# A change to a kernel

A Trainium2 kernel in Tile. Each change is traced through the code before it is run; then its result is given, and at the end why.

## The inputs

From the reference program:

~~~python
D_MODEL = 2048
BATCH = 1
SEQ = 256
DEPTH = 1
N_META = 16
EPS = 1e-6
HEAD_DIM = 64
N_Q_HEADS = 16
N_KV_HEADS = 2
GROUP = N_Q_HEADS // N_KV_HEADS
WINDOW = 128
BLOCK = 128
Q_DIM = N_Q_HEADS * HEAD_DIM
KV_DIM = N_KV_HEADS * HEAD_DIM
LRU_WIDTH = 1024
LRU_BLOCKS = 16
LRU_BW = LRU_WIDTH // LRU_BLOCKS
CONV_W = 4
LRU_C = 8.0
IN_DIM = Q_DIM + 2 * KV_DIM + 2 * LRU_WIDTH
MIX_DIM = Q_DIM + LRU_WIDTH
PEER_HEADS = 8
N_KEYS = 128
N_EXPERTS = N_KEYS * N_KEYS
PEER_TOPK = 16
PEER_DK = 256
PEER_DK_HALF = PEER_DK // 2
PEER_CHUNK = 128
kernel_name = "hymba_swa_rglru_peer_block"
_drawn_inputs = setup_inputs
def setup_inputs(seed: int = 0) -> dict:
    key = jax.random.key(seed)
    ks = jax.random.split(key, 24)
    f32 = jnp.float32
    def nrm(k, shape, scale):
        return jax.random.normal(k, shape, f32) * scale
    def gain(k, shape):
        return 1.0 + 0.02 * jax.random.normal(k, shape, f32)
    u_a = jax.random.uniform(ks[10], (DEPTH, LRU_WIDTH), f32, 0.9, 0.999)
    sig_l = u_a ** (1.0 / LRU_C)
    lru_lambda = jnp.log(sig_l) - jnp.log1p(-sig_l)
    return {
        "x": jax.random.normal(ks[0], (BATCH, SEQ, D_MODEL), f32),
        "meta_tokens": nrm(ks[1], (N_META, D_MODEL), 1.0),
        "norm_mix_g": gain(ks[2], (DEPTH, D_MODEL)),
        "w_in": nrm(ks[3], (DEPTH, D_MODEL, IN_DIM), D_MODEL ** -0.5),
        "b_in": nrm(ks[4], (DEPTH, IN_DIM), 0.02),
        "sinks": nrm(ks[5], (DEPTH, N_Q_HEADS), 0.5),
        "conv_w": nrm(ks[6], (DEPTH, CONV_W, LRU_WIDTH), CONV_W ** -0.5),
        "conv_b": nrm(ks[7], (DEPTH, LRU_WIDTH), 0.02),
        "w_r": nrm(ks[8], (DEPTH, LRU_BLOCKS, LRU_BW, LRU_BW), LRU_BW ** -0.5),
        "b_r": nrm(ks[9], (DEPTH, LRU_BLOCKS, LRU_BW), 0.02),
        "w_i": nrm(ks[11], (DEPTH, LRU_BLOCKS, LRU_BW, LRU_BW), LRU_BW ** -0.5),
        "b_i": nrm(ks[12], (DEPTH, LRU_BLOCKS, LRU_BW), 0.02),
        "lru_lambda": lru_lambda,
        "gn_attn_g": gain(ks[13], (DEPTH, Q_DIM)),
        "gn_lru_g": gain(ks[14], (DEPTH, LRU_WIDTH)),
        "w_out": nrm(ks[15], (DEPTH, MIX_DIM, D_MODEL), MIX_DIM ** -0.5),
        "norm_ffn_g": gain(ks[16], (DEPTH, D_MODEL)),
        "peer_wq": nrm(ks[17], (DEPTH, D_MODEL, PEER_HEADS * PEER_DK), D_MODEL ** -0.5),
        "peer_sub_keys": nrm(ks[18], (DEPTH, PEER_HEADS, 2, N_KEYS, PEER_DK_HALF), PEER_DK_HALF ** -0.5),
        "peer_u": nrm(ks[19], (DEPTH, N_EXPERTS, D_MODEL), D_MODEL ** -0.5),
        "peer_v": nrm(ks[20], (DEPTH, N_EXPERTS, D_MODEL), 0.5),
        "final_norm_g": gain(ks[21], (D_MODEL,)),
    }
def setup_inputs(seed=0):
    import zlib
    import numpy as np
    out = dict(_drawn_inputs(seed))
    spreads = {}
    factors = {'sinks': 7.096, 'b_r': 5.897, 'b_i': 4.55, 'final_norm_g': 2.764}
    for name, (base, spread) in spreads.items():
        noise = np.random.default_rng([zlib.crc32(name.encode()), seed]).standard_normal(out[name].shape)
        drawn = base * np.exp(spread * noise) if base else spread * noise
        out[name] = __import__('jax').numpy.asarray(drawn.astype(out[name].dtype))
    for name, factor in factors.items():
        out[name] = (out[name] * factor).astype(out[name].dtype)
    return out
~~~

## The kernel

This version passes the check below. Parts that the changes do not touch are left out, as marked.

~~~python
from contextlib import ExitStack
import concourse.bass as bass
import concourse.tile as tile
from concourse import mybir
from concourse.masks import make_identity
from concourse._compat import with_exitstack
F32 = mybir.dt.float32
F32R = mybir.dt.float32r
I32 = mybir.dt.int32
U32 = mybir.dt.uint32
AF = mybir.ActivationFunctionType
ALU = mybir.AluOpType
AX = mybir.AxisListType
PSUM = bass.MemoryType.PSUM
DRAM = bass.MemoryType.DRAM
D = 2048
KD = 16
NM = 16
S = 256
T = NM + S
EPS = 1e-6
NEG = -1e30
LOW = -3.0e38
NKEY = 128
NH = 8
TOPK = 16
G1, G2, CW, CB, BR, BI, LAM, GNR, GNA, BIN = 0, 16, 32, 64, 72, 80, 88, 96, 104, 112
NPAR = 138
XB, KB_, VB, QB, GB = 0, 8, 9, 10, 18
NBS = [16, 8, 5, 4, 3, 2, 2, 2]
OFFS = [0, 16, 24, 29, 33, 36, 38, 40]
NCAND = 50
# ... lines 33 to 39 stand in the diff
    V, SC, PE, GP = nc.vector, nc.scalar, nc.tensor, nc.gpsimd
    cst = ctx.enter_context(tc.tile_pool(name="cst", bufs=1))
    st = ctx.enter_context(tc.tile_pool(name="st", bufs=4))
    dr = ctx.enter_context(tc.tile_pool(name="dr", bufs=1, space=DRAM))
    h2_d = dr.tile([128, KD, S], F32, name="h2_d")
# ... lines 45 to 51 stand in the diff
    epsc = cst.tile([128, 1], F32, name="epsc")
    c8 = cst.tile([128, 8], F32, name="c8")
    rs2c = cst.tile([128, 2], F32, name="rs2c")
    sinks = cst.tile([128, 16], F32, name="sinks")
    def pcol(base, i):
        return par[:, base + i:base + i + 1]
    def bcast(ap, shape):
# ... lines 59 to 64 stand in the diff
    def at(slot, fn):
        later.setdefault(slot, []).append(fn)
    def load(src):
        raw = st.tile([128, 1024], F32, tag="raw", name="raw", bufs=3)
        nc.sync.dma_start(raw, src)
        return raw
    def split(raw):
        out = []
# ... lines 73 to 81 stand in the diff
        for k in range(8):
            hi, lo = parts[k // 4]
            c = slice(128 * (k % 4), 128 * (k % 4) + 128)
            PE.matmul(acc, hi[:, c], xh[:, k0 + k, :], start=first and k == 0, stop=False)
            PE.matmul(acc, hi[:, c], xl[:, k0 + k, :], start=False, stop=False)
            PE.matmul(acc, lo[:, c], xh[:, k0 + k, :], start=False, stop=last and k == 7)
    def acc_tile():
        return ps.tile([128, 512], F32, tag="acc", name="acc", bufs=4)
# ... lines 90 to 104 stand in the diff
        p = aux_tile()
        PE.matmul(p[:, :n], ones, ssq, start=True, stop=True)
        sd = pool.tile([128, T], F32, tag="sd", name="sd", bufs=1)
        SC.activation(sd[:, :n], p[:, :n], AF.Sqrt, bias=epsc, scale=1.0 / width)
        V.reciprocal(dst, sd[:, :n])
    f2x, f1x, f0x = ExitStack(), ExitStack(), ExitStack()
    f2 = f2x.enter_context(tc.tile_pool(name="f2", bufs=1))
    f1 = f1x.enter_context(tc.tile_pool(name="f1", bufs=1))
    f0 = f0x.enter_context(tc.tile_pool(name="f0", bufs=1))
    hT = f2.tile([128, KD, T], F32, tag="t3", name="hT")
    xgh = f0.tile([128, KD, T], F32R, name="xgh")
    xgl = f0.tile([128, KD, T], F32R, name="xgl")
    rstd1 = f0.tile([128, T], F32, name="rstd1")
    rstd2 = f2.tile([128, S], F32, name="rstd2")
    ss2 = f2.tile([128, S], F32, name="ss2")
    ssA = f1.tile([128, S], F32, name="ssA")
    ssL = f1.tile([128, S], F32, name="ssL")
    rsA = f1.tile([128, S], F32, name="rsA")
    rsL = f1.tile([128, S], F32, name="rsL")
    masks = f1.tile([128, T], F32, name="masks")
    mask0 = f1.tile([128, NM + 128], F32, name="mask0")
    bd = f1.tile([128, 2, 8, 128], F32, tag="mah", name="bd")
    kT = f1.tile([128, T], F32, name="kT")
    vT = f1.tile([128, T], F32, name="vT")
    vz = f1.tile([128, 3, 2, 128], F32, name="vz")
    xp = f1.tile([128, 2, T + 3], F32, name="xp")
    mLh = f1.tile([128, 8, S], F32R, name="mLh")
    mLl = f1.tile([128, 8, S], F32R, name="mLl")
    mAl = f1.tile([128, 8, S], F32R, name="mAl")
    t1 = f2.tile([128, 2, 8, T], F32, tag="t1", name="lru1")
# ... lines 135 to 146 stand in the diff
        nc.sync.dma_start(hT[:, 12:16, :], hT_d[:, 12:16, :])
    def xg(k):
        SC.activation(xgh[:, k, :], hT[:, k, :], AF.Copy, scale=pcol(G1, k))
# ... lines 150 to 156 stand in the diff
        GP.memset(xp, 0.0)
        GP.memset(bd, 0.0)
        for i, wd in enumerate((wr_d, wi_d)):
            for e in range(2):
                GP.dma_start(bd[64 * e:64 * e + 64, i, :, 64 * e:64 * e + 64],
                             wd[:, e].rearrange("b c d -> c b d"))
        GP.memset(vz, 0.0)
        GP.memset(masks, 0.0)
        GP.affine_select(out=masks[:, NM:NM + 128], in_=masks[:, NM:NM + 128], pattern=[[1, 128]],
                         compare_op=ALU.is_ge, fill=NEG, base=-1, channel_multiplier=-1)
        GP.affine_select(out=masks[:, NM + 128:], in_=masks[:, NM + 128:], pattern=[[-1, 128]],
# ... lines 168 to 184 stand in the diff
        V.scalar_tensor_tensor(sp[1], lam, -1.0, lam, ALU.mult, ALU.max)
        SC.activation(sp[1], sp[1], AF.Exp, scale=-1.0)
        V.tensor_scalar(sp[2], sp[1], 2.0, None, ALU.add)
        V.reciprocal(sp[2], sp[2])
        V.tensor_tensor(sp[1], sp[1], sp[2], ALU.mult)
        V.tensor_tensor(sp[2], sp[1], sp[1], ALU.mult)
        V.tensor_scalar(sp[3], sp[2], 1.0 / 17, 1.0 / 15, ALU.mult, ALU.add)
        for d in (13, 11, 9, 7, 5, 3, 1):
            V.tensor_tensor(sp[3], sp[3], sp[2], ALU.mult)
            V.tensor_scalar(sp[3], sp[3], 1.0 / d, None, ALU.add)
        V.tensor_tensor(sp[3], sp[3], sp[1], ALU.mult)
        V.scalar_tensor_tensor(sp[3], sp[3], 2.0, sp[0], ALU.mult, ALU.add)
        V.tensor_scalar(c8, sp[3], -8.0, None, ALU.mult)
# ... lines 198 to 204 stand in the diff
            x = xp[:, b % 2, :]
            evict(acc, XB + b, 0, x[:, 3:])
            c = tC[:, b, :]
            V.tensor_scalar(c, x[:, 0:T], pcol(CW, b), pcol(CB, b), ALU.mult, ALU.add)
            for tap in range(1, 4):
                V.scalar_tensor_tensor(c, x[:, tap:tap + T], pcol(CW, tap * 8 + b), c, ALU.mult, ALU.add)
        return post
    def lru_gates(b):
# ... lines 213 to 227 stand in the diff
    CH = [(0, NM), (NM, 128), (NM + 128, 128)]
    def v_rows():
        for c, (o, n) in enumerate(CH):
            p = aux_tile()
            PE.transpose(p[:n, :128], vT[:, o:o + n], ident)
            for e in range(2):
# ... lines 234 to 238 left out
    def q_post(j):
        def post(acc):
            qTs[j] = f1.tile([128, S], F32, tag="q", name="q", bufs=3)
            evict(acc, QB + j, NM, qTs[j])
        return post
    def scores(j, tb):
        nk = NM + 128 * (tb + 1)
        mk = masks if tb else mask0
        q = qTs[j]
        s = f1.tile([128, 2, T + 1], F32, tag="s", name="s", bufs=3)
        nm = f1.tile([128, 4], F32, tag="nm", name="nm", bufs=3)
        for e in range(2):
            p = aux_tile()
            PE.matmul(p[:, :nk], q[64 * e:64 * e + 64, tb * 128:tb * 128 + 128],
                      kT[64 * e:64 * e + 64, :nk], start=True, stop=True)
# ... lines 254 to 261 stand in the diff
        sTs[j, tb] = s
    def turn(j, tb):
        s = sTs.pop((j, tb))
        out = []
        for e in range(2):
            p = aux_tile()
            for c, (o, n) in enumerate(CH[:tb + 2]):
                PE.transpose(p[:n, c * 128:c * 128 + 128], s[:, e, o:o + n], ident)
            pT = f1.tile([128, 3, 128], F32, tag="pT", name="pT", bufs=4)
            V.tensor_copy(pT[:NM, 0, :], p[:NM, 0:128])
            SC.activation(pT[:, 1:tb + 2, :], p[:, 128:128 * (tb + 2)].rearrange("p (c t) -> p c t", t=128), AF.Copy)
            out.append(pT)
        pTs[j, tb] = out
    def weigh(j, tb):
        pT = pTs.pop((j, tb))
        po = aux_tile()
        for e in range(2):
            for c, (o, n) in enumerate(CH[:tb + 2]):
                PE.matmul(po[:, :128], vz[:n, c, e, :], pT[e][:n, c, :], start=(e == 0 and c == 0), stop=(e == 1 and c == tb + 1))
        if tb == 0:
            oTs[j] = f1.tile([128, S], F32, tag="o", name="o", bufs=2)
        V.tensor_copy(oTs[j][:, tb * 128:tb * 128 + 128], po[:, :128])
# ... lines 284 to 290 stand in the diff
            SC.activation(sq, o, AF.Square)
            GP.tensor_tensor(ss, ss, sq, ALU.add)
        SC.activation(mh[:, j, :], o, AF.Copy, scale=pcol(gb, j))
# ... lines 294 to 329 stand in the diff
            if n == 0:
                f0x.close()
                box["f3x"] = ExitStack()
# ... lines 333 to 355 stand in the diff
            if n == 0:
                SC.activation(ss2, h2T[:, n, :], AF.Square)
            else:
                sq = box["f3"].tile([128, S], F32, tag="sq2", name="sq2")
                SC.activation(sq, h2T[:, n, :], AF.Square)
                GP.tensor_tensor(ss2, ss2, sq, ALU.add)
            if n % 4 == 3:
                GP.dma_start(h2_d[:, n - 3:n + 1, :], h2T[:, n - 3:n + 1, :])
# ... lines 364 to 370 stand in the diff
    for n in range(NLEAD, KD):
        add(wout_d[n, 1], out_first(n))
        add(wout_d[n, 0], out_second(n))
    def open_wq():
        box["f3x"].close()
        f1x.close()
        xx = box["xx"] = ExitStack()
        xpool = box["xpool"] = xx.enter_context(tc.tile_pool(name="xpool", bufs=1, side="right"))
# ... lines 379 to 385 stand in the diff
        box["top"] = rp.tile([128, 2, 16, 16], F32, name="top")
        box["tix"] = rp.tile([128, 2, 16, 16], U32, name="tix")
        box["f4x"] = ExitStack()
        f4 = box["f4"] = box["f4x"].enter_context(tc.tile_pool(name="f4", bufs=2))
        box["sk"] = f4.tile([128, 16, NKEY], F32, name="skT", bufs=1)
        GP.dma_start(box["sk"], sk_d)
    def norm2():
        rstd_row(ss2, S, D, rstd2, box["f4"])
        p = aux_tile()
        for tb in range(2):
            PE.matmul(p[:, tb:tb + 1], ss2[:, tb * 128:tb * 128 + 128], ones[:, 0:1], start=True, stop=True)
        SC.activation(rs2c, p[:, 0:2], AF.Sqrt, bias=epsc, scale=1.0 / D)
        V.reciprocal(rs2c, rs2c)
    def xnorm(k):
        tm = box["f4"].tile([128, S], F32, tag="xn", name="xn")
        xh, xl = box["x"]
        V.scalar_tensor_tensor(tm, box["h2T"][:, k, :], pcol(G2, k), rstd2, ALU.mult, ALU.mult)
        SC.activation(xh[:, k, :], tm, AF.Copy)
        V.tensor_tensor(xl[:, k, :], tm, xh[:, k, :].bitcast(F32), ALU.subtract)
    def top_scores(tb, hp):
        s = box["s"][:, tb, hp, :]
        for r in range(2):
            m = box["top"][:, tb, hp, 8 * r:8 * r + 8]
            V.max(out=m, in_=s)
            V.max_index(out=box["tix"][:, tb, hp, 8 * r:8 * r + 8], in_max=m, in_values=s)
            if r == 0:
                V.match_replace(out=s, in_to_replace=m, in_values=s, imm_value=LOW)
    def key_scores(hp):
        q = box.pop(("q", hp))
        p = aux_tile()
        for tb in range(2):
            PE.matmul(p[:, tb * 128:tb * 128 + 128], q[:, tb * 128:tb * 128 + 128], box["sk"][:, hp, :], start=True, stop=True)
        SC.activation(box["s"][:, :, hp, :], p[:, :256].rearrange("p (b k) -> p b k", k=128), AF.Copy)
        for tb in range(2):
            box["tops"].append((tb, hp))
    def wq_post(hp):
        def post(acc):
            q = box["f4"].tile([128, S], F32, tag="q", name="q")
            SC.activation(q, acc, AF.Copy)
            box["q", hp] = q
        return post
# ... lines 427 to 433 stand in the diff
    at(wq0, norm2)
    for hp in range(16):
        s_ = add_block(wq_d[hp], xr_src, S, wq_post(hp))
# ... lines 437 to 450 stand in the diff
        ecan = rp.tile([128, NH, NCAND], F32, name="ecan")
        best = rp.tile([128, NH, 16], F32, name="best")
        pos = rp.tile([128, NH, 16], U32, name="pos")
        posf = rp.tile([128, NH, 16], F32, name="posf")
        es = rp.tile([128, NH, 16], F32, name="es")
# ... lines 456 to 459 left out
        for tb in range(2):
            V.tensor_copy(ixf, tix[:, tb])
            xv = ixf.rearrange("p (h q) k -> p h q k", q=2)[:, :, 0, :]
            V.tensor_scalar(xv, xv, 128.0, None, ALU.mult)
            yield 400
            for src, dst in ((top[:, tb], cand), (ixf, ecan)):
                sv = src.rearrange("p (h q) k -> p h q k", q=2)
                a_, b_ = sv[:, :, 0, :], sv[:, :, 1, :]
                for a in range(8):
                    nb = NBS[a]
                    V.tensor_tensor(dst[:, :, OFFS[a]:OFFS[a] + nb], b_[:, :, 0:nb],
                                    bcast(a_[:, :, a:a + 1], [128, NH, nb]), ALU.add)
                V.tensor_tensor(dst[:, :, 42:50], a_[:, :, 8:16], bcast(b_[:, :, 0:1], [128, NH, 8]), ALU.add)
# ... lines 473 to 483 left out
            for h in range(NH):
# ... lines 485 to 487 left out
                V.tensor_tensor(eq, eq, bcast(ecan[:, h, None, :], [128, 16, NCAND]), ALU.mult)
                yield 900
                V.tensor_reduce(out=es[:, h, :], in_=eq, axis=AX.X, op=ALU.add)
                yield 900
            V.tensor_copy(zs, best[:, :, 0])
            V.tensor_tensor(best, best, bcast(zs[:, :, None], [128, NH, 16]), ALU.subtract)
            SC.activation(best, best, AF.Exp, scale=rs2c[:, tb:tb + 1])
# ... lines 495 to 500 left out
            V.tensor_reduce(out=zs, in_=best, axis=AX.X, op=ALU.add)
            V.reciprocal(zs, zs)
            V.tensor_tensor(best, best, bcast(zs[:, :, None], [128, NH, 16]), ALU.mult)
            yield 400
            p = aux_tile()
            for i, src in enumerate((es, posf, best)):
                PE.transpose(p[:, i * 128:i * 128 + 128], src.rearrange("p h k -> p (h k)"), ident)
# ... lines 508 to 515 stand in the diff
        box["wbx"] = ExitStack()
        wpb = box["wbx"].enter_context(tc.tile_pool(name="wpb", bufs=1, side="right"))
# ... lines 518 to 524 stand in the diff
        for t0 in range(0, S + 2, 2):
            if prev is not None:
                oa, ob, tt = prev
# ... lines 528 to 546 stand in the diff
                pc = p.rearrange("p t c -> p c t")
                for w, lo, hi in ((box["wA"], 0, C_A), (box["wB"], C_A, NKEY)):
                    m = min(max(k, lo), hi)
                    if m > lo:
                        d = w[:, :m - lo, q0:q0 + 4]
                        V.tensor_tensor(d, d, pc[:, lo:m, :], ALU.mult)
                    if m < hi:
                        SC.activation(w[:, m - lo:, q0:q0 + 4], pc[:, m:hi, :], AF.Copy)
                state["t"] = q0 + 4
# ... lines 556 to 561 stand in the diff
                try:
                    state["budget"] -= next(box["r"])
                except StopIteration:
                    to_gates()
                    box["gg"] = gates()
# ... lines 567 to 569 left out
    def wslot(c):
        return box["wA"][:, c, :] if c < C_A else box["wB"][:, c - C_A, :]
    def open_a():
        box["f4x"].close()
        f2x.close()
        box["wax"] = ExitStack()
        wpa = box["wax"].enter_context(tc.tile_pool(name="wpa", bufs=1))
        box["wA"] = wpa.tile([128, C_A, S], F32, name="wA")
        box["pax"] = ExitStack()
        box["pa"] = box["pax"].enter_context(tc.tile_pool(name="pa", bufs=2))
        box["r"] = routing()
    def a_post(c):
        def post(acc):
            if c == C_A - 1 and not state["gates"]:
                for _ in box["r"]:
                    pass
                to_gates()
                box["gg"] = gates()
            w = wslot(c)
            t = state["t"]
            if t > 0:
                tm = box["pa"].tile([128, S], F32, tag="ht", name="ht")
                SC.activation(tm[:, :t], acc[:, :t], AF.Gelu_apprx_tanh)
                if t < S:
                    SC.activation(w[:, t:], acc[:, t:], AF.Gelu_apprx_tanh)
                V.tensor_tensor(w[:, :t], w[:, :t], tm[:, :t], ALU.mult)
            else:
                SC.activation(w, acc, AF.Gelu_apprx_tanh)
            state["c"] = c + 1
        return post
    x_src = lambda: box["x"]
    a0 = len(items)
    at(a0, open_a)
    for c in range(NKEY):
        s_ = add_block(u_d[c], x_src, S, a_post(c))
        at(s_ - 1, lambda: pump(PUMP))
        at(s_, lambda: pump(PUMP))
    def close_a():
        for _ in box["gg"]:
            pass
        box["pax"].close()
        ps_x.close()
        box["bx"] = ExitStack()
        pob = box["bx"].enter_context(tc.tile_pool(name="pob", bufs=1, space=PSUM, reuse_waits="tile"))
        pb = box["pb"] = box["bx"].enter_context(tc.tile_pool(name="pb", bufs=2))
        box["o"] = [[pob.tile([128, 512], F32, name=f"oacc{tb}_{q}") for q in range(4)] for tb in range(2)]
        box["hring"] = box["xpool"].tile([128, 2, 2, S], F32R, tag="xh", name="hring")
        fin = box["fin"] = box["xpool"].tile([128, 8, 512], F32, tag="xl", name="fin")
        GP.dma_start(fin[:, 0:4, :], bass.AP(tensor=fg_d.tensor, offset=fg_d.offset, ap=[[0, 128], [512, 4], [1, 512]]))
        idr = box["idr"] = pb.tile([128, 128], F32R, name="idr", bufs=1)
        V.tensor_copy(idr, ident)
        w_split(0)
    def w_split(c):
        pb = box["pb"]
        wh = pb.tile([128, 2, S], F32R, tag="wh", name="wh")
        wl = pb.tile([128, 2, S], F32R, tag="wl", name="wl")
        src = box["wA"][:, c:c + 2, :] if c < C_A else box["wB"][:, c - C_A:c - C_A + 2, :]
        SC.activation(wh, src, AF.Copy)
        V.tensor_tensor(wl, src, wh.bitcast(F32), ALU.subtract)
        box["w", c] = (wh, wl)
    def b_mm(c, hf, tb, parts, q):
        wh, wl = box["w", c - c % 2]
        ts_ = slice(tb * 128, tb * 128 + 128)
        ci = c % 2
        o = box["o"][tb][hf * 2 + q]
        vh, vl = parts[q]
        first, last = c == 0, c == NKEY - 1
        return ((o, wh[:, ci, ts_], vh, first, False), (o, wh[:, ci, ts_], vl, False, False),
                (o, wl[:, ci, ts_], vh, False, last))
    def emit(l):
        for o, a, b, s0, s1 in l:
            PE.matmul(o, a, b, start=s0, stop=s1)
    def b_half(c, hf):
        def fn(parts):
            if c < NKEY - 1:
                for tb in range(2):
                    l = [b_mm(c, hf, tb, parts, q) for q in range(2)]
                    for i in range(3):
                        emit([l[q][i] for q in range(2)])
# ... lines 649 to 654 stand in the diff
                        for h in range(2):
                            for q in range(2):
                                emit(b_mm(c, h, tb, both[h], q))
                        finish(tb)
            if c % 2 == 0 and hf == 1 and c + 2 < NKEY:
                w_split(c + 2)
            if c % 8 == 4 and hf == 0:
                residual(c // 8)
        return fn
    def residual(k):
        hr = box["pb"].tile([128, S], F32, tag="hr", name="hr")
        GP.dma_start(hr, h2_d[:, k, :])
        hh = box["hring"][:, k % 2]
        SC.activation(hh[:, 0, :], hr, AF.Copy)
        V.tensor_tensor(hh[:, 1, :], hr, hh[:, 0, :].bitcast(F32), ALU.subtract)
        def mm():
            for tb in range(2):
                for i in range(2):
                    PE.matmul(box["o"][tb][k // 4][:, (k % 4) * 128:(k % 4) * 128 + 128],
                              hh[:, i, tb * 128:tb * 128 + 128], box["idr"], start=False, stop=False)
        at(box["i"] + 3, mm)
    def finish(tb):
        pb, fin = box["pb"], box["fin"]
        zz = pb.tile([128, 8], F32, tag="zz", name="zz")
        for q in range(4):
            junk = pb.tile([128, 512], F32, tag="junk", name="junk", bufs=1)
            SC.activation(junk, box["o"][tb][q], AF.Square, accum_out=zz[:, q:q + 1])
# ... lines 682 to 690 stand in the diff
    for c in range(NKEY):
        for hf in range(2):
            add(v_d[c, :, hf * 1024:hf * 1024 + 1024], b_half(c, hf))
    start_up()
    xg(0)
    xg(1)
    nxt = split(raw0[0])
    for k in range(2, 8):
        xg(k)
    consts()
    for i, (src, fn) in enumerate(items):
# ... lines 702 to 711 stand in the diff
        for f in later.pop(i, []):
            f()
    box["bx"].close()
    box["wax"].close()
    box["wbx"].close()
    box["xx"].close()
def _layout(x, meta_tokens, norm_mix_g, w_in, b_in, sinks, conv_w, conv_b, w_r, b_r, w_i, b_i,
# ... lines 719 to 723 left out
    hT = c(h.T.reshape(KD, 128, T).transpose(1, 0, 2))
# ... lines 725 to 733 left out
    def colsT(a):
        return a.reshape(-1, 128).T
    par = c(np.concatenate([
# ... lines 737 to 745 left out
    v = c(peer_v[0].reshape(128, 128, D))
    return {
        "hT": hT, "par": par, "sink": c(sinks[0][np.array(order)]), "fg": c(final_norm_g), "win": win,
# ... lines 749 to 751 left out
def kernel(**inputs):
# ... lines 753 to 758 left out
    out = nc.dram_tensor("out", (S, D), F32, kind="ExternalOutput").ap()
# ... lines 760 to 762 left out
    return r.results[0]["out"].reshape(1, S, D)
~~~

## The check

Each version is built for the chip and then run in the instruction-level simulator with its race detector on. The run must end, and the outputs must be finite and agree with the reference within bounds. A version can fail by a data race, a semaphore race, a deadlock, NaN or inf, wrong values, a read of memory that it has not written, or a refusal by the build. The simulator fills memory that was never written with NaN and refuses most reads of bytes that still belong to an earlier tile. Tile gives a tile its slot at its first write; tiles of one tag take their slots in the order in which the code first writes them, while other ready work may be reordered; a deadlock over slots is found when the kernel is built.

## Change 1, to the kernel above

~~~diff
--- before.py
+++ after.py
@@ -33,7 +33,8 @@
 C_A = 88
 C_B = NKEY - C_A
 NLEAD = 3
-PUMP = 1100.0
+NS1 = 1
+PUMP = 1200.0
 @with_exitstack
 def trunk_kernel(ctx, tc, hT_d, par_d, sink_d, fg_d, win_d, wr_d, wi_d, wout_d, wq_d, sk_d, u_d, v_d, out_d):
     nc = tc.nc
@@ -45,7 +46,6 @@
     ps_x = ExitStack()
     ps = ps_x.enter_context(tc.tile_pool(name="ps", bufs=4, space=PSUM))
     par = cst.tile([128, NPAR], F32, name="par")
-    GP.dma_start(par, par_d)
     ident = cst.tile([128, 128], F32, name="ident")
     iota = cst.tile([128, 128], F32, name="iota")
     ones = cst.tile([128, 128], F32, name="ones")
@@ -59,6 +59,7 @@
         return ap.to_broadcast(shape)
     items = []
     later = {}
+    box = {}
     def add(src, fn):
         items.append((src, fn))
         return len(items) - 1
@@ -73,9 +74,9 @@
         for i in range(2):
             r = raw[:, 512 * i:512 * i + 512]
             hi = st.tile([128, 512], F32R, tag="hi", name="hi")
-            SC.activation(hi, r, AF.Copy)
+            box["hi"] = SC.activation(hi, r, AF.Copy)
             lo = st.tile([128, 512], F32R, tag="lo", name="lo")
-            V.tensor_tensor(lo, r, hi.bitcast(F32), ALU.subtract)
+            box["lo"] = V.tensor_tensor(lo, r, hi.bitcast(F32), ALU.subtract)
             out.append((hi, lo))
         return out
     def mm_half(acc, parts, xh, xl, k0, first, last):
@@ -90,15 +91,15 @@
     def aux_tile():
         return ps.tile([128, 512], F32, tag="aux", name="aux", bufs=4)
     def add_block(w_blk, xs, n, post):
-        box = {}
+        mine = {}
         def first(parts):
-            box["a"] = acc_tile()[:, :n]
+            mine["a"] = acc_tile()[:, :n]
             xh, xl = xs()
-            mm_half(box["a"], parts, xh, xl, 0, True, False)
+            mm_half(mine["a"], parts, xh, xl, 0, True, False)
         def second(parts):
             xh, xl = xs()
-            mm_half(box["a"], parts, xh, xl, 8, False, True)
-            post(box["a"])
+            mm_half(mine["a"], parts, xh, xl, 8, False, True)
+            post(mine["a"])
         add(w_blk[0], first)
         return add(w_blk[1], second)
     def rstd_row(ssq, n, width, dst, pool):
@@ -135,12 +136,16 @@
     t2 = f2.tile([128, 2, 8, T], F32, tag="t2", name="lru2")
     tA, tC = t1[:, 0], t1[:, 1]
     tR, tI = t2[:, 0], t2[:, 1]
-    box = {}
     raw0 = {}
+    seen = set()
     def start_up():
-        nc.sync.dma_start(hT[:, 0:2, :], hT_d[:, 0:2, :])
+        GP.memset(epsc, EPS)
+        warm = f1.tile([128, 1], F32, name="warm")
+        SC.activation(warm, epsc, AF.Copy)
+        nc.sync.dma_start(par, par_d)
+        nc.scalar.dma_start(hT[:, 0:2, :], hT_d[:, 0:2, :])
         raw0[0] = load(items[0][0])
-        nc.sync.dma_start(hT[:, 2:4, :], hT_d[:, 2:4, :])
+        nc.scalar.dma_start(hT[:, 2:4, :], hT_d[:, 2:4, :])
         nc.sync.dma_start(hT[:, 4:8, :], hT_d[:, 4:8, :])
         raw0[1] = load(items[1][0])
         nc.sync.dma_start(hT[:, 8:12, :], hT_d[:, 8:12, :])
@@ -150,7 +155,6 @@
         V.scalar_tensor_tensor(xgl[:, k, :], hT[:, k, :], pcol(G1, k), xgh[:, k, :].bitcast(F32), ALU.mult, ALU.subtract)
     def consts():
         GP.memset(ones, 1.0)
-        GP.memset(epsc, EPS)
         make_identity(nc, ident)
         GP.iota(iota, pattern=[[1, 128]], base=0, channel_multiplier=0, allow_small_or_imprecise_dtypes=True)
         GP.dma_start(sinks, bass.AP(tensor=sink_d.tensor, offset=sink_d.offset, ap=[[0, 128], [1, 16]]))
@@ -168,17 +172,22 @@
                          compare_op=ALU.is_ge, fill=NEG, base=0, channel_multiplier=1)
         GP.memset(mask0[:, :NM], 0.0)
         GP.tensor_copy(mask0[:, NM:], masks[:, NM + 128:])
-    def norm1():
-        sqa = f1.tile([128, 4, T], F32, tag="sqa", name="sqa")
-        sm = [f1.tile([128, T], F32, tag=f"sm{i}", name=f"sm{i}") for i in range(2)]
-        for k in range(0, KD, 4):
+    sm = [f1.tile([128, T], F32, tag=f"sm{i}", name=f"sm{i}") for i in range(2)]
+    def norm1(k):
+        sqa = f1.tile([128, 4, T], F32, tag="sqa", name="sqa", bufs=2)
+        with tc.issue_after(box["hi"].ins):
             SC.activation(sqa, hT[:, k:k + 4, :], AF.Square)
-            d = sm[0] if k == 0 else sm[1]
+        d = sm[0] if k == 0 else sm[1]
+        with tc.issue_after(box["lo"].ins):
             V.tensor_reduce(out=d, in_=sqa.rearrange("p k t -> p t k"), axis=AX.X, op=ALU.add)
             if k:
                 V.tensor_tensor(sm[0], sm[0], sm[1], ALU.add)
-        rstd_row(sm[0], T, D, rstd1, f1)
+        if k == 12:
+            rstd_row(sm[0], T, D, rstd1, f1)
     def decay():
+        with tc.issue_after(box["lo"].ins), tc.issue_after(box["hi"].ins):
+            decay_()
+    def decay_():
         sp = [f1.tile([128, 8], F32, name=f"sp{i}") for i in range(4)]
         lam = par[:, LAM:LAM + 8]
         V.tensor_scalar(sp[0], lam, -1.0, 0.0, ALU.mult, ALU.max)
@@ -198,7 +207,7 @@
     def evict(acc, b, lo_t, dst, func=AF.Identity):
         n = T - lo_t
         tm = f0.tile([128, T], F32, tag="evt", name="evt", bufs=2)
-        V.tensor_tensor(tm[:, :n], acc[:, lo_t:], rstd1[:, lo_t:], ALU.mult)
+        V.tensor_tensor(tm[:, :n], acc, rstd1[:, lo_t:], ALU.mult)
         SC.activation(dst, tm[:, :n], func, bias=pcol(BIN, b))
     def xb_post(b):
         def post(acc):
@@ -213,15 +222,17 @@
         for i, (dst, bb) in enumerate(((tR, BR), (tI, BI))):
             p = aux_tile()
             PE.matmul(p[:, :T], bd[:, i, b, :], tC[:, b, :], start=True, stop=True)
-            SC.activation(dst[:, b, :], p[:, :T], AF.Sigmoid, bias=pcol(bb, b))
+            box["sig"] = SC.activation(dst[:, b, :], p[:, :T], AF.Sigmoid, bias=pcol(bb, b))
         V.tensor_tensor(tC[:, b, :], tI[:, b, :], tC[:, b, :], ALU.mult)
     def lru_decay(b):
-        SC.activation(tA[:, b, :], tR[:, b, :], AF.Exp, scale=c8[:, b:b + 1])
-        SC.activation(tR[:, b, :], tR[:, b, :], AF.Tanh, scale=c8[:, b:b + 1])
+        with tc.issue_after(box["sig"].ins):
+            SC.activation(tA[:, b, :], tR[:, b, :], AF.Exp, scale=c8[:, b:b + 1])
+            box["tanh"] = SC.activation(tR[:, b, :], tR[:, b, :], AF.Tanh, scale=c8[:, b:b + 1])
         SC.activation(tI[:, b, :], tA[:, b, :], AF.Square)
         V.scalar_tensor_tensor(tR[:, b, :], tI[:, b, :], 1.0, tR[:, b, :], ALU.add, ALU.mult)
     def lru_mult(b):
-        SC.activation(tR[:, b:b + 2, :], tR[:, b:b + 2, :], AF.Sqrt, scale=-1.0)
+        with tc.issue_after(box["exp"].ins):
+            box["sqrt"] = SC.activation(tR[:, b:b + 2, :], tR[:, b:b + 2, :], AF.Sqrt, scale=-1.0)
     def lru_scan(b):
         V.tensor_tensor(tC[:, b, :], tC[:, b, :], tR[:, b, :], ALU.mult)
         V.tensor_tensor_scan(tR[:, b, :], tA[:, b, :], tC[:, b, :], 0.0, ALU.mult, ALU.add)
@@ -254,8 +265,9 @@
             V.scalar_tensor_tensor(s[:, e, :nk], p[:, :nk], 0.125, mk[:, :nk], ALU.mult, ALU.add)
         GP.tensor_copy(s[:, :, nk:nk + 1], sinks[:, 2 * j:2 * j + 2].rearrange("p (e o) -> p e o", o=1))
         V.tensor_reduce(out=nm[:, 0:2], in_=s[:, :, :nk + 1], axis=AX.X, op=ALU.max, negate=True)
-        for e in range(2):
-            SC.activation(s[:, e, :nk + 1], s[:, e, :nk + 1], AF.Exp, bias=nm[:, e:e + 1], accum_out=nm[:, 2 + e:3 + e])
+        with tc.issue_after(box["sig"].ins):
+            for e in range(2):
+                box["exp"] = SC.activation(s[:, e, :nk + 1], s[:, e, :nk + 1], AF.Exp, bias=nm[:, e:e + 1], accum_out=nm[:, 2 + e:3 + e])
         V.reciprocal(nm[:, 2:4], nm[:, 2:4])
         for e in range(2):
             V.tensor_scalar(s[:, e, :nk], s[:, e, :nk], nm[:, 2 + e:3 + e], None, ALU.mult)
@@ -284,7 +296,8 @@
         if tb == 1:
             mixed(oTs.pop(j), j, GNA, ssA, box["mAh"], mAl)
     def mixed(o, j, gb, ss, mh, ml):
-        if j == 0:
+        if id(ss) not in seen:
+            seen.add(id(ss))
             SC.activation(ss, o, AF.Square)
         else:
             sq = f1.tile([128, S], F32, tag="sq", name="sq", bufs=2)
@@ -294,36 +307,43 @@
         V.scalar_tensor_tensor(ml[:, j, :], o, pcol(gb, j), mh[:, j, :].bitcast(F32), ALU.mult, ALU.subtract)
     def gate_post(b):
         def post(acc):
-            g = f1.tile([128, S], F32, tag="g", name="g", bufs=2)
-            evict(acc, GB + b, NM, g, AF.Gelu_apprx_tanh)
-            V.tensor_tensor(g, g, tR[:, b, NM:], ALU.mult)
-            mixed(g, b, GNR, ssL, mLh, mLl)
+            g = f1.tile([128, S], F32, tag="g", name="g", bufs=4)
+            V.tensor_tensor(g, acc, rstd1[:, NM:], ALU.mult)
+            at(max(box["i"], 42 + b), lambda: gate_mix(b, g))
         return post
+    def gate_mix(b, g):
+        with tc.issue_after(box["sqrt"].ins):
+            SC.activation(g, g, AF.Gelu_apprx_tanh, bias=pcol(BIN, GB + b))
+        V.tensor_tensor(g, g, tR[:, b, NM:], ALU.mult)
+        mixed(g, b, GNR, ssL, mLh, mLl)
     xg_src = lambda: (xgh, xgl)
+    xt_src = lambda: (xgh[:, :, NM:], xgl[:, :, NM:])
     for b in range(8):
         s_ = add_block(win_d[XB + b], xg_src, T, xb_post(b))
-        at(s_ + 1, lambda b=b: lru_gates(b))
+        at(s_ + 2, lambda b=b: lru_gates(b))
     s_ = add_block(win_d[KB_], xg_src, T, lambda acc: evict(acc, KB_, 0, kT))
     s_ = add_block(win_d[VB], xg_src, T, lambda acc: evict(acc, VB, 0, vT))
     at(s_ + 1, v_rows)
-    at(2, decay)
+    at(7, decay)
+    for k in range(4):
+        at(NS1 + k // 2, lambda k=k: norm1(4 * k))
     def open_mAh():
         box["mAh"] = f1.tile([128, 8, S], F32R, tag="mah", name="mAh")
     at(18, open_mAh)
     for b in range(8):
-        at(18 + b, lambda b=b: lru_decay(b))
-        at(27 + b, lambda b=b: lru_scan(b))
+        at(18 + 2 * b, lambda b=b: lru_decay(b))
+        at(40 + b // 2, lambda b=b: lru_scan(b))
     for b in range(0, 8, 2):
-        at(26, lambda b=b: lru_mult(b))
+        at(39, lambda b=b: lru_mult(b))
     for j in range(8):
-        s_ = add_block(win_d[QB + j], xg_src, T, q_post(j))
+        s_ = add_block(win_d[QB + j], xt_src, S, q_post(j))
         for tb in range(2):
             at(s_ + 1 + tb, lambda j=j, tb=tb: scores(j, tb))
             at(s_ + 3 + tb, lambda j=j, tb=tb: turn(j, tb))
             at(s_ + 4 + tb, lambda j=j, tb=tb: weigh(j, tb))
     at(s_ + 7, lambda: rstd_row(ssA, S, 1024, rsA, f1))
     for b in range(8):
-        s_ = add_block(win_d[GB + b], xg_src, T, gate_post(b))
+        s_ = add_block(win_d[GB + b], xt_src, S, gate_post(b))
     accs = {}
     def out_first(n):
         def fn(parts):
@@ -333,23 +353,26 @@
                 box["f3"] = box["f3x"].enter_context(tc.tile_pool(name="f3", bufs=2))
                 box["xr"] = [f2.tile([128, KD, S], F32R, tag=t, name=f"xr{t}") for t in ("t1", "t2")]
                 box["h2T"] = f2.tile([128, KD, S], F32, tag="t3", name="h2T")
-            accs[n] = acc_tile().rearrange("p (h t) -> p h t", t=S)
-            mm_half(accs[n][:, 0, :], parts, box["mAh"], mAl, 0, True, True)
-            hb = box["f3"].tile([128, S], F32, tag="hb", name="hb", bufs=4)
-            GP.dma_start(hb, hT_d[:, n, NM:])
+            acc = acc_tile()[:, :S]
+            mm_half(acc, parts, box["mAh"], mAl, 0, True, True)
+            if n % 4 == 0:
+                box["hb"] = box["f3"].tile([128, 4, S], F32, tag="hb", name="hb", bufs=2)
+                GP.dma_start(box["hb"], hT_d[:, n:n + 4, NM:])
+            hb = box["hb"][:, n % 4, :]
             ha = box["f3"].tile([128, S], F32, tag="ha", name="ha", bufs=4)
-            V.tensor_tensor(ha, accs[n][:, 0, :], rsA, ALU.mult)
+            V.tensor_tensor(ha, acc, rsA, ALU.mult)
             GP.tensor_tensor(ha, ha, hb, ALU.add)
-            accs[n] = (accs[n], ha)
+            accs[n] = ha
         return fn
     def out_second(n):
         def fn(parts):
-            acc, ha = accs.pop(n)
+            ha = accs.pop(n)
+            acc = acc_tile()[:, :S]
             xrh, xrl = box["xr"]
             h2T = box["h2T"]
-            mm_half(acc[:, 1, :], parts, mLh, mLl, 0, True, True)
+            mm_half(acc, parts, mLh, mLl, 0, True, True)
             hl = box["f3"].tile([128, S], F32, tag="hl", name="hl")
-            V.tensor_tensor(hl, acc[:, 1, :], rsL, ALU.mult)
+            V.tensor_tensor(hl, acc, rsL, ALU.mult)
             V.tensor_tensor(h2T[:, n, :], hl, ha, ALU.add)
             SC.activation(xrh[:, n, :], h2T[:, n, :], AF.Copy, scale=pcol(G2, n))
             V.scalar_tensor_tensor(xrl[:, n, :], h2T[:, n, :], pcol(G2, n), xrh[:, n, :].bitcast(F32), ALU.mult, ALU.subtract)
@@ -364,7 +387,7 @@
         return fn
     for n in range(NLEAD):
         s_ = add(wout_d[n, 1], out_first(n))
-        if n == 0:
+        if n == 1:
             at(s_, lambda: rstd_row(ssL, S, 1024, rsL, f1))
     for n in range(NLEAD):
         add(wout_d[n, 0], out_second(n))
@@ -379,7 +402,7 @@
         box["x"] = [xpool.tile([128, KD, S], F32R, tag=t, name=t) for t in ("xh", "xl")]
         idp = xx.enter_context(tc.tile_pool(name="idp", bufs=1, side="right"))
         box["id"] = [idp.tile([128, S], F32, name=f"idT{i}") for i in range(2)]
-        box["g"] = [idp.tile([128, S], F32R, name=f"gT{i}") for i in range(2)]
+        box["g"] = idp.tile([128, S], F32, name="gT")
         rx = box["rx"] = ExitStack()
         rp = box["rp"] = rx.enter_context(tc.tile_pool(name="rp", bufs=1, side="right"))
         box["s"] = rp.tile([128, 2, 16, NKEY], F32, name="s_sb")
@@ -427,7 +450,8 @@
     box["tops"] = []
     def do_top():
         if box["tops"]:
-            top_scores(*box["tops"].pop(0))
+            with tc.issue_after(box["lo"].ins):
+                top_scores(*box["tops"].pop(0))
     xr_src = lambda: box["xr"]
     wq0 = len(items)
     at(wq0 - 1, open_wq)
@@ -437,14 +461,12 @@
         at(s_ + 1, lambda hp=hp: key_scores(hp))
         at(s_, lambda hp=hp: xnorm(hp))
         at(s_, do_top)
-        if hp % 2:
-            at(s_ - 1, do_top)
     state = {"c": 0, "t": 0, "budget": 0.0, "gates": False}
     def routing():
         rp, top, tix, idT = box["rp"], box["top"], box["tix"], box["id"]
-        gh, gl = box["g"]
+        gT = box["g"]
         while box["tops"]:
-            do_top()
+            top_scores(*box["tops"].pop(0))
             yield 1010
         ixf = rp.tile([128, 16, 16], F32, name="ixf")
         cand = rp.tile([128, NH, NCAND], F32, name="cand")
@@ -508,8 +530,7 @@
             sl = slice(tb * 128, tb * 128 + 128)
             V.tensor_copy(idT[0][:, sl], p[:, 0:128])
             V.tensor_copy(idT[1][:, sl], p[:, 128:256])
-            SC.activation(gh[:, sl], p[:, 256:384], AF.Copy)
-            V.tensor_tensor(gl[:, sl], p[:, 256:384], gh[:, sl].bitcast(F32), ALU.subtract)
+            SC.activation(gT[:, sl], p[:, 256:384], AF.Copy)
             yield 900
     def to_gates():
         box["rx"].close()
@@ -518,7 +539,7 @@
         box["wB"] = wpb.tile([128, C_B, S], F32, name="wB")
         state["gates"] = True
     def gates():
-        idT, (gh, gl) = box["id"], box["g"]
+        idT, gT = box["id"], box["g"]
         pa = box["pa"]
         prev = None
         p = None
@@ -528,19 +549,17 @@
                 if tt % 4 == 0:
                     p = aux_tile().rearrange("p (t c) -> p t c", c=128)
                 for i in range(2):
-                    for h in range(2):
-                        PE.matmul(p[:, tt % 4 + i, :], ob[:, h, i, :], oa[:, i, :], start=h == 0, stop=h == 1)
+                    PE.matmul(p[:, tt % 4 + i, :], ob[:, i, :], oa[:, i, :], start=True, stop=True)
             if t0 < S:
                 sl = slice(t0, t0 + 2)
-                oa = pa.tile([128, 2, 128], F32R, tag="oa", name="oa", bufs=2)
+                oa = pa.tile([128, 2, 128], F32, tag="oa", name="oa", bufs=2)
                 on = pa.tile([128, 2, 128], F32, tag="on", name="on", bufs=2)
-                ob = pa.tile([128, 2, 2, 128], F32R, tag="ob", name="ob", bufs=2)
+                ob = pa.tile([128, 2, 128], F32, tag="ob", name="ob", bufs=2)
                 io = bcast(iota[:, None, :], [128, 2, 128])
                 V.tensor_tensor(oa, io, bcast(idT[0][:, sl, None], [128, 2, 128]), ALU.is_equal)
                 V.tensor_tensor(on, io, bcast(idT[1][:, sl, None], [128, 2, 128]), ALU.is_equal)
-                for h, g in ((0, gh), (1, gl)):
-                    for i in range(2):
-                        SC.activation(ob[:, h, i, :], on[:, i, :], AF.Copy, scale=g[:, t0 + i:t0 + i + 1].bitcast(F32))
+                for i in range(2):
+                    SC.activation(ob[:, i, :], on[:, i, :], AF.Copy, scale=gT[:, t0 + i:t0 + i + 1])
             if prev is not None and prev[2] % 4 == 2:
                 q0 = prev[2] - 2
                 k = state["c"]
@@ -556,6 +575,9 @@
             prev = (oa, ob, t0) if t0 < S else None
             yield "slot"
     def pump(ns):
+        with tc.issue_after(box["lo"].ins):
+            pump_(ns)
+    def pump_(ns):
         state["budget"] = min(state["budget"] + ns, 1500.0)
         if not state["gates"]:
             while state["budget"] > 0:
@@ -649,6 +671,8 @@
             else:
                 if hf == 0:
                     box["last"] = parts
+                    warm = box["pb"].tile([128, 1], F32, name="warm", bufs=1)
+                    SC.activation(warm, box["w", c - 1][0][:, 0, 0:1].bitcast(F32), AF.Sqrt, scale=0.0)
                 else:
                     both = (box["last"], parts)
                     for tb in range(2):
@@ -682,9 +706,13 @@
         V.tensor_reduce(out=zz[:, 4:5], in_=zz[:, 0:4], axis=AX.X, op=ALU.add)
         SC.activation(zz[:, 5:6], zz[:, 4:5], AF.Sqrt, bias=epsc, scale=1.0 / D)
         V.reciprocal(zz[:, 6:7], zz[:, 5:6])
-        for q in range(4):
+        for q in (3, 0, 1, 2):
             ot = fin[:, 4 + q, :]
-            V.scalar_tensor_tensor(ot, box["o"][tb][q], zz[:, 6:7], fin[:, q, :], ALU.mult, ALU.mult)
+            if q == 3:
+                SC.activation(ot, box["o"][tb][q], AF.Copy, scale=zz[:, 6:7])
+                GP.tensor_tensor(ot, ot, fin[:, q, :], ALU.mult)
+            else:
+                V.scalar_tensor_tensor(ot, box["o"][tb][q], zz[:, 6:7], fin[:, q, :], ALU.mult, ALU.mult)
             nc.sync.dma_start(out_d[tb * 128:tb * 128 + 128, q * 512:q * 512 + 512], ot)
     b0 = len(items)
     at(b0 - 1, close_a)
@@ -702,10 +730,9 @@
         box["i"] = i
         cur = nxt
         if i == 0:
-            nxt = split(raw0[1])
             for k in range(8, KD):
                 xg(k)
-            norm1()
+            nxt = split(raw0[1])
         elif i + 1 < len(items):
             nxt = split(load(items[i + 1][0]))
         fn(cur)
~~~

### Trace

1. The diff, in order.
 - `NS1 = 1`, and `PUMP` goes to 1200.
 - The load of `par` moves into `start_up`, and `box` is created earlier.
 - `split` keeps its last two instructions in `box["hi"]` and `box["lo"]`. `add_block` uses a private `mine`.
 - `start_up` sets `epsc`, adds `warm` and moves two `hT` loads to the scalar queue.
 - `norm1(k)` becomes four pieces placed by `at`, with `sqa` at `bufs=2`. `decay` moves to slot 7.
 - `evict` reads all of `acc`. Q and gate blocks use 256 columns through `xt_src`.
 - `lru_gates`, `lru_decay`, `lru_mult` and `lru_scan` move slots and gain `issue_after` edges.
 - The gate work splits into `gate_post` and `gate_mix`, with tag `g` at 4. `seen` replaces `j == 0`.
 - `out_first` and `out_second` take separate accumulators, and `hb` loads four rows at once.
 - `g` becomes one F32 tile `gT`. `oa` and `ob` become F32 with one matmul.
 - `pump` and `do_top` gain ordering edges, and half of the `do_top` slots go.
 - The tail gets a Sqrt `warm`, and quarter 3 goes through ScalarE and GpSimd.

2. `start_up`. `GP.memset(epsc, EPS)` precedes `SC.activation(warm, epsc, AF.Copy)`, so `warm` reads written bytes. `par` is loaded before `xg(0)` reads `pcol(G1, 0)`, and DMA on SP or ACT is legal. `raw0[1]` is loaded before `nxt = split(raw0[1])` in trip 0. This closes with the order of the `start_up` lines.

3. Item numbering. `add_block` adds two items per block. XB block 0 is items 0 and 1, XB block 1 is items 2 and 3, and XB block 7 is items 14 and 15. K is 16 and 17, V is 18 and 19, Q runs from 20 to 35, and the gates from 36 to 51. Each trip of the main loop does a split (the last trip none), then `fn(cur)`, then `for f in later.pop(i, []): f()`.

4. `rstd1`: who writes it, and when? The sole writer is `rstd_row(sm[0], T, D, rstd1, f1)`, whose last line is `V.reciprocal(dst, sd[:, :n])`. It now stands under `if k == 12`. The slots come from `at(NS1 + k // 2, lambda k=k: norm1(4 * k))`. With `NS1 = 1`:
 - k=0 gives slot 1, `norm1(0)`.
 - k=1 gives slot 1, `norm1(4)`.
 - k=2 gives slot 2, `norm1(8)`.
 - k=3 gives slot 2, `norm1(12)`.
 So `rstd1` is first written in the deferred list of trip 2.

5. Who reads `rstd1` first? Trip 0 runs `first` of XB block 0, which has no post. Trip 1 runs `second`, which ends in `post(mine["a"])`. That is `xb_post(0)`, whose body calls `evict(acc, XB + b, 0, x[:, 3:])` at once. `evict` issues `V.tensor_tensor(tm[:, :n], acc, rstd1[:, lo_t:], ALU.mult)`. This read is traced in trip 1, before the slot-1 functions and a whole trip before the write.

6. Could something rescue that read? In the old code `norm1()` was called whole in trip 0, before `fn(cur)`, and that call is removed. `consts` and `start_up` do not touch `rstd1`. Dependencies are recorded in the order in which the code traces accesses, so the later reciprocal becomes a write after this read and not its source. The scheduler therefore cannot move the reciprocal ahead of it. Nor does `issue_after` help, because it covers the `norm1` instructions and hangs them behind an earlier `lo`. The tile also has no slot at the read, since its first write is later. The read of all 272 columns finds bytes that were never written, on every schedule. From XB block 1 (post in trip 3) onward the value exists.

7. Could the ordering edges form a cycle? Each `issue_after` target is already traced. The split in trip i waits for the slots of parts consumed in trip i-1, since `hi` and `lo` have 4 buffers with 2 taken per split. Those matmuls are traced earlier. No edge points from an earlier instruction to a later one, so this suspicion closes.

8. The LRU chain. `lru_gates(7)` is at 17, `lru_decay(0)` at 18 and `lru_decay(7)` at 32. `lru_mult` is at 39, after the last `scores` at 37 sets `box["exp"]`. Scans run from 40 to 43. `gate_mix(0)` is at 42 and `gate_mix(4)` at 46; `gate_mix(7)` is registered and popped in trip 51, after `fn(cur)`. At most three or four `g` tiles live together: `g4` is allocated at 45, and `g0` was consumed at 42. This closes with `max(box["i"], 42 + b)`.

9. Shapes. In Q, `acc` has 256 columns and `rstd1[:, NM:]` has 256. In XB both have 272. `xt_src` yields `[128, 16, 256]`, which matches. All fit one 2 KiB bank.

10. Space while `f0` is open, in bytes per partition:
 - `cst` 2272
 - `st` 28672
 - `f2` 54272
 - `f0` 38080
 - `f1` about 82240, with `sqa` at 8704 and `g` at 4096
 The total is about 205536 against about 208 KiB usable, by the Trainium skill's page "SBUF — State Buffer". It fits. In the last phase `g` loses 1024 bytes and `warm` adds 32.

11. Output part. `hb` for n=0 serves n=0 to 3, and the n=4 load takes the second buffer. `rsL` is made at item 53 and first read at item 55. `box["mAh"]` is unaffected.

12. Gates and tail. `oa` and `ob` are both F32, so the matmul operands agree. Each `p[:, tt % 4 + i, :]` is written by one matmul with `start=True`, on disjoint columns, with nothing accumulated afterwards. In `finish`, ScalarE reads PSUM, and GpSimd reads only `ot` and `fin`, which are SBUF. That respects the Trainium skill's page "PSUM — Partial Sum Buffer", which bars GpSimd from PSUM.

13. Weighing. One fault was found, and it is certain: `evict` of XB block 0 reads `rstd1` in trip 1, while `norm1(12)` creates it in trip 2. Whether it is caught as a read of a tile without a slot or of unwritten bytes, the kind is the same. It could also surface as NaN in `xp`, or as a stall over the slot, but both are less direct. The forecast is a read of memory never written.

Verdict before the run: it reads memory that it has not written, or goes out of bounds (chance of passing: 3 in 100).

### Result

The version read memory that it had not written, or went out of bounds.

~~~text
RuntimeError: Attempt to read data for sbuf tensor rstd1_87 (id: 17) accessed memory that's uninitialized
~~~

## Trying a fix

Steps 4 to 6 of the trace already found this. The `rstd1` of the message is the tile that `evict` reads for XB block 0 in trip 1, with `norm1(12)` due in slot 2. Deferring only that post past `norm1(12)` keeps the four spread pieces.

~~~diff
--- before.py
+++ after.py
@@ -320,5 +320,5 @@
     xt_src = lambda: (xgh[:, :, NM:], xgl[:, :, NM:])
     for b in range(8):
-        s_ = add_block(win_d[XB + b], xg_src, T, xb_post(b))
+        s_ = add_block(win_d[XB + b], xg_src, T, lambda acc, b=b: at(max(box["i"], NS1 + 1), lambda: xb_post(b)(acc)))
         at(s_ + 2, lambda b=b: lru_gates(b))
     s_ = add_block(win_d[KB_], xg_src, T, lambda acc: evict(acc, KB_, 0, kT))
~~~

In trip 1 the post of XB block 0 is appended to slot 2, behind `norm1(8)` and `norm1(12)`, which were registered before the loop. `lru_gates(0)` follows in slot 3, so `tC` is ready. Later XB posts run at the end of their own trip, two trips before their gates. Holding the first `acc` one trip longer leaves buffers free among four. SBUF totals stay unchanged. The main risk is a later fault of the change that this early stop hid. Chance of passing: 86 in 100.

The patched version passed the check.

The run confirms the deferral: the check passes, though the patched version was not run on a chip. The patch cures the fault, since block 0's read now follows the write, and `NS1` and the four spread pieces stay. "Deferring only that post" is inexact: all eight XB posts now go through `at`, so blocks 1 to 7 are traced behind `lru_gates(b - 1)` of the same slot. Block 0 holds its accumulator one trip longer.

## Why change 1 failed

The rule that decides the case is the main loop's order together with the check's refusal of memory never written: `fn(cur)` is traced before `later.pop(i, [])`, and a read traced before the only write gets no dependency on it.

In the first kernel, `norm1()` ran whole in trip 0 before `fn(cur)`, which protected the same `evict`.

A chip would be harmed too (not run): block 0 would be scaled by whatever bytes lay there, since nothing in the code makes the row first.

The trace in hindsight. Steps 4 to 6 decided it, and their slots 1, 1, 2, 2 for the four pieces hold on a recount.

One clause of step 6 speaks of the build, not of the run: "The tile also has no slot at the read". The message names a placed sbuf tensor whose bytes were uninitialized, so the read had an address when it ran. The result also settles step 13's doubt about form: an uninitialized read, not a stall over the slot and not NaN in `xp`.

Three clauses are inexact, without effect on the verdict. Step 6 says that `issue_after` covers the `norm1` instructions, but the `rstd_row` call under `if k == 12`, with its reciprocal, stands outside both `with` blocks, and the `AF.Square` inside is hung behind `box["hi"]`, not behind a `lo`. Step 1 gives `issue_after` edges to all four LRU functions, but only `lru_decay` and `lru_mult` gain them. Step 1 also says that half of the `do_top` slots go; 8 of 24 go, a third.

To carry over. When a one-piece computation is cut into parts hung on later slots, compare the slot of the last part, which writes the result, with the trip of the first post that reads it, and remember that `fn(cur)` is traced before that trip's deferred list.
